# A change to a kernel

A Trainium2 kernel in raw Bass. Each change is traced through the code before it is run; then its result is given, and at the end why.

## The inputs

From the reference program:

~~~python
D_MODEL = 1024
BATCH = 1
SEQ = 512
DEPTH = 1
SSD_HEADDIM = 64
SSD_HEADS = 24
SSD_INNER = SSD_HEADS * SSD_HEADDIM
SSD_GROUPS = 4
SSD_STATE = 128
SSD_CONV = 5
SSD_CHUNK = 128
SSD_BC = 2 * SSD_GROUPS * SSD_STATE
XBC_DIM = SSD_INNER + SSD_BC
S5_GROUP = 16
S5_WIDTH = 768
S5_GROUPS = S5_WIDTH // S5_GROUP
S5_STATE = 64
N_BRANCHES = 2
IN_COLS = SSD_INNER + XBC_DIM + 2 * SSD_HEADS + S5_WIDTH + N_BRANCHES * D_MODEL
SPLITS = (SSD_INNER, SSD_INNER + XBC_DIM, SSD_INNER + XBC_DIM + 2 * SSD_HEADS,
          SSD_INNER + XBC_DIM + 2 * SSD_HEADS + S5_WIDTH)
N_EXPERTS = 16
EXPERT_FF = 2816
CAPACITY_FACTOR = 2
DEEPNORM_ALPHA = (2.0 * DEPTH) ** 0.25
DEEPNORM_BETA = (8.0 * DEPTH) ** -0.25
LN_EPS = 1e-5
RMS_EPS = 1e-5
F32 = jnp.float32
kernel_name = "hybrid_ssd_s5_ec_moe_deepnorm"
~~~

The reference program's inputs, by name, type and shape:

~~~text
x: float32 [1, 512, 1024]
w_in: float32 [1, 1024, 6960]
conv_w: float32 [1, 5, 2560]
conv_b: float32 [1, 2560]
ssd_a_log_f: float32 [1, 24]
ssd_a_log_b: float32 [1, 24]
ssd_dt_bias_f: float32 [1, 24]
ssd_dt_bias_b: float32 [1, 24]
ssd_d: float32 [1, 24]
ssd_norm_g: float32 [1, 1536]
w_out_ssd: float32 [1, 1536, 1024]
s5_a_re_f: float32 [1, 48, 64]
s5_a_im_f: float32 [1, 48, 64]
s5_log_step_f: float32 [1, 48]
s5_a_re_b: float32 [1, 48, 64]
s5_a_im_b: float32 [1, 48, 64]
s5_log_step_b: float32 [1, 48]
s5_b_re: float32 [1, 48, 64, 16]
s5_b_im: float32 [1, 48, 64, 16]
s5_c_re: float32 [1, 48, 16, 64]
s5_c_im: float32 [1, 48, 16, 64]
s5_d: float32 [1, 768]
w_glu_a: float32 [1, 768, 1024]
w_glu_b: float32 [1, 768, 1024]
w_o: float32 [1, 1024, 1024]
ln1_g: float32 [1, 1024]
ln1_b: float32 [1, 1024]
w_router: float32 [1, 1024, 16]
w_e1: float32 [1, 16, 1024, 2816]
w_e3: float32 [1, 16, 1024, 2816]
w_e2: float32 [1, 16, 2816, 1024]
ln2_g: float32 [1, 1024]
ln2_b: float32 [1, 1024]
~~~

## The kernel

This version passes the check below. Parts that the changes do not touch are left out, as marked.

~~~python
from contextlib import ExitStack
import numpy as np
import concourse.bass as bass
from concourse import mybir
F32 = mybir.dt.float32
ALU = mybir.AluOpType
ACT = mybir.ActivationFunctionType
AX = mybir.AxisListType
P = 128
D_MODEL, SEQ = 1024, 512
KT = D_MODEL // P
TT = SEQ // P
HEADS, HEADDIM, GROUPS = 24, 64, 4
HG = HEADS // GROUPS
GI = HG * HEADDIM
INNER = HEADS * HEADDIM
XBC = INNER + 2 * GROUPS * P
CONV = 5
S5_W, S5_K, S5_P = 768, 16, 64
S5_G = S5_W // S5_K
GP = S5_G // 2
T = 4
NC = SEQ // T
PARAMS = 24
QB = 4
NQ = GP // QB
FINE = 16
COL_Z, COL_XBC = 0, INNER
COL_DT = COL_XBC + XBC
COL_U = COL_DT + 2 * HEADS
COL_GA = COL_U + S5_W
COL_GB = COL_GA + D_MODEL
EXPERTS, FF = 16, 2816
CAP = 2 * SEQ // EXPERTS
PAIRS = EXPERTS // 2
BANKS = [(512 * i, min(512, FF - 512 * i)) for i in range(6)]
# ... lines 37 to 42 stand in the diff
TWO_PI = 2 * np.pi
PI_1 = 6.28125
PI_2 = float(np.float32(np.floor((TWO_PI - PI_1) * 2 ** 22) / 2 ** 22))
PI_3 = float(np.float32(TWO_PI - PI_1 - PI_2))
ROUND = 12582912.0
PI_LIM = 3.1415925
class Space:
    def __init__(self, arena, at, end):
        self.arena, self.at, self.end = arena, at, end
    def take(self, *shape, parts=P):
        n = int(np.prod(shape))
        v = self.arena[0:parts, self.at:self.at + n]
        self.at += n
        assert self.at <= self.end, (self.at, self.end)
        if len(shape) > 1:
            names = "abcdef"[:len(shape)]
            v = v.rearrange(f"p ({' '.join(names)}) -> p {' '.join(names)}", **dict(zip(names, shape)))
        return v
class Steps:
    def __init__(self, eng, sem):
        self.eng, self.sem, self.n = eng, sem, 0
    def done(self, ins):
        ins.then_inc(self.sem, 1)
        self.n += 1
        return ins
    def wait(self):
        self.eng.wait_ge(self.sem, self.n)
    def link(self, ins):
        self.done(ins)
        self.wait()
# ... lines 73 to 90 left out
def expert_groups():
    return [g for p in range(PAIRS) for g in [(w, p, j) for w in range(2) for j in range(ROW_BLOCKS)] + [(2, p, j) for j in range(BLOCKS)]]
def ring_places(sizes, start, end, aside):
    at, places, behind = start, [], []
    for u, n in enumerate(sizes):
# ... lines 96 to 105 left out
def encoder(nc, A, out):
    SL = weight_slices()
    GROUPS_E = expert_groups()
    group_at = {g: i for i, g in enumerate(GROUPS_E)}
    unit_size = [2 * FF if g[0] < 2 else BANKS[g[2]][1] // P * D_MODEL for g in GROUPS_E for e in range(2)]
# ... lines 111 to 124 left out
    with ExitStack() as ctx:
        WORDS = 57040
        arena = ctx.enter_context(nc.sbuf_tensor("arena", [P, WORDS], F32))
        ps = ctx.enter_context(nc.psum_tensor("ps", [P, 8, 512], F32))
        def sem(name):
            return ctx.enter_context(nc.semaphore(name))
        C = Space(arena, 0, 2440)
        ident, eps_col = C.take(P), C.take(1)
# ... lines 133 to 154 left out
        S = Space(arena, R.at, s5_end)
        x_nat = S.take(TT, D_MODEL)
# ... lines 157 to 188 left out
        S = Space(arena, R.at, top)
        xs = S.take(TT, INNER)
        bn = S.take(TT, GROUPS * P)
        bT, cT = S.take(GROUPS, SEQ), S.take(GROUPS, SEQ)
        zg_odd, zg_even = S.take(TT, GI), S.take(TT, GI)
        zg = (zg_even, zg_odd)
        ty5 = Space(arena, S.at - TT * GI, top).take(S5_W // P, SEQ)
        st = S.take(2, 2, TT - 1, GI)
        xw = S.take(2, GI)
        ty = S.take(5, GI)
        rms = S.take(2, 4)
        S2 = Space(arena, S.at, top)
        xraw = S2.take(4, SEQ + CONV - 1)
        cacc = S2.take(4, SEQ)
        xc = S2.take(4, SEQ)
        S = Space(arena, S.at, top)
        dmat, emat, gmat = S.take(2, HG, P), S.take(HG, P), S.take(2, HG, P)
        S = Space(arena, S2.at - 4 * SEQ, top)
        rhs_f, rhs_b = S.take(HG, P), S.take(HG, P)
        bc_prod = S.take(SEQ)
        S = Space(arena, late_at, top)
        small_at = S.at
        mix = S.take(TT, D_MODEL)
        mixT = S.take(2, KT, P)
        mix_end = S.at
        aside_at = S.at
        x_res = S.take(TT, D_MODEL)
# ... lines 216 to 221 stand in the diff
        sg_u = S.take(TT, 512)
        tmix = S.take(512)
        m_bank = ((0, 2, 3, 4), (1, 5, 6, 7))
        def x_bank(c, j):
            return 0 if c == TT - 1 and j else 1
        o_bank = ((3, 4), (6, 7))
        acc = x_res
        ASIDE = 7
        unit_place, unit_behind = ring_places(unit_size, ring_at, WORDS, {ASIDE: aside_at})
        S = Space(arena, small_at, mix_end)
        slot_no = S.take(CAP)
        aff, slotv = S.take(TT, EXPERTS), S.take(TT, EXPERTS)
        S3 = Space(arena, S.at, small_at + D_MODEL)
        logit, ex_t = S3.take(TT, EXPERTS), S3.take(TT, EXPERTS)
        sm = S3.take(3, TT)
        top64 = S3.take(2, CAP, parts=EXPERTS)
        threshold = S3.take(1, parts=EXPERTS)
        work = S3.take(2 * P, parts=EXPERTS)
        ones_l, m_le_l = S3.take(P), S3.take(P)
        over = Space(arena, S3.at, mix_end).take(TT, 2, EXPERTS)
        hid = S.take(FF)
        sel, selg = S.take(TT, 2, CAP), S.take(TT, 2, CAP)
        selgT = S.take(TT, P)
        xin = S.take(KT, P)
        ye = hT.rearrange("p a b -> p (a b)")
        names = """b_loaded params_loaded broadcasts_loaded consts_ready xT_ps xT_copied vec_ps u_ps u_copied u_stored u_loaded
        dt_ps dt_abs dt_exp dt_ln da_ready seg_ps seg_exp ls_filled step_exp lr_ready tanh_done theta_ready
        sin_done v_ready w_ready rot_angle rot_sin rot_ready gate_ps gate_copied g_stored sg_loaded bd_ready
        toep_ps toep_built toep_stored toep_loaded wT_ps wT_copied F_ps F_read par_ready conv_tap sel_built
        tab_ready X_ready y5_ps y5_copied y5_stored yT5_loaded ysT_ready slice_used dve_step act_step
        pool_step m_cleared maps_cleared xbc_ps xbc_raw conv_done silu_done nat_ps nat_copied z_ps z_silu
        xw_ready st_ps carried cb_ps segm_ps segm_exp mats_ready dmat_ready bc_ready g_ready yd_ps y_read gate_ready rms_sqrt
        yn_ready yt_ps yt_copied mix_ps mix_sig mix_read glu_done mix_ready mixT_ps mixT_copied wo_ps wo_read
        var_ready std_ready h_ready xres_loaded ln_loaded hT_ps hT_copied wr_loaded logit_ps max_ready
        rexp_done aff_ready affT_ps late_consts threshold_ready threshold_ps over_ready slot_ps wr_scaled rows_ps
        sel_ready xin_ps xin_copied
        selT_ps selT_copied up_ps silu_half hid_ready hidT_ps hidT_copied y_ps ye_copied sc_ps acc_added group_used ln2_var
        ln2_std ln2_rows ln2_scale ln2_scaled ln2_ready ln2_last out_stored""".split()
        sems = {n: sem(n) for n in names}
        x_loaded = [sem(f"x_loaded_{i}") for i in range(TT)]
        slice_loaded = [sem(f"slice_loaded_{i}") for i in range(NW)]
        unit_loaded = [sem(f"unit_loaded_{i}") for i in range(LANDINGS)]
        s = type("Sems", (), sems)
        w_rows = {n: w_dram[n] for n in w_dram}
        group_released, n_used = {}, 0
        for g in GROUPS_E:
            which, p, j = g
            if which < 2 and j == ROW_BLOCKS - 1:
                group_released[g] = (s.up_ps, 6 * (2 * p + which + 1))
            elif which == 2 and j == BLOCKS - 1:
                group_released[g] = (s.y_ps, 2 * (p + 1))
            else:
                n_used += 1
                group_released[g] = (s.group_used, n_used)
        block = ctx.enter_context(nc.Block())
        @block.sync
        def _(sp):
            for c in range(TT):
                sp.dma_start(x_nat[:, c], A["x"][0][P * c:P * c + P]).then_inc(x_loaded[c], 16)
            def released(i):
                if i < FIRST_GATE:
                    return (s.u_ps, U_SLICES[i + 1]) if i < 3 else (s.dt_ps, 1)
                if i < FIRST_XBC:
                    return s.gate_ps, TT * (i - FIRST_GATE + 1)
                if i < FIRST_Z:
                    return s.xbc_ps, 4 * (i - FIRST_XBC + 1)
# ... lines 288 to 293 left out
            def slices(i0, i1):
                for i in range(i0, i1):
                    name, k0, nk, c0, w = SL[i]
                    if i >= NW:
                        sp.wait_ge(*released(i - NW))
                    src = w_rows[name].rearrange("(k p) n -> p k n", p=P)[:, k0:k0 + nk, c0:c0 + w]
                    sp.dma_start(wring[:, i % NW, 0:nk, 0:w], src).then_inc(slice_loaded[i % NW], 16)
            def toeplitz_blocks(q):
                sp.wait_ge(s.toep_built, q + 1)
                sp.dma_start(toep_dram.rearrange("(g j) w -> j g w", j=2 * S5_K)[:, QB * q:QB * q + QB, :],
                             toep.rearrange("p g i k -> p g (i k)")).then_inc(s.toep_stored, 16)
                sp.wait_ge(s.toep_stored, 16 * (q + 1))
                for b in range(2):
                    for t in range(T):
# ... lines 308 to 310 left out
                        sp.dma_start(M[r0:r0 + S5_K, QB * q:QB * q + QB, b * T * S5_K:(b + 1) * T * S5_K], src).then_inc(s.toep_loaded, 16)
            def y_to_dram(q):
                sp.wait_ge(s.y5_copied, q + 1)
                for b in range(2):
                    for t in range(T):
                        r0 = b * T * S5_K + t * S5_K
                        dst = y_dram.rearrange("(g b k) t c -> b t k g c", b=2, k=S5_K)[b, t, :, QB * q:QB * q + QB, :]
                        sp.dma_start(dst, y5[r0:r0 + S5_K].rearrange("p (g c) -> p g c", g=QB)).then_inc(s.y5_stored, 16)
            slices(0, FIRST_GATE + 1)
            sp.dma_start(w_r[:, 0], A["w_router"][0].rearrange("(k p) e -> p k e", p=P)).then_inc(s.wr_loaded, 16)
            sp.wait_ge(s.u_stored, 16 * (S5_W // P))
            for b in range(2):
                for t in range(T):
                    r0 = b * T * S5_K + t * S5_K
                    sp.dma_start(U[r0:r0 + S5_K], u_dram.rearrange("(g b j) s c -> b s j g c", b=2, j=S5_K)[b, t]).then_inc(s.u_loaded, 16)
            slices(FIRST_GATE + 1, FIRST_GATE + 2)
            sp.wait_ge(s.m_cleared, 1)
# ... lines 328 to 337 left out
            sp.wait_ge(s.gate_ready, (GROUPS - 1) * TT)
            sp.wait_ge(s.y5_stored, 16 * 2 * T * NQ)
            sp.dma_start(ty5, y_dram.rearrange("(n p) t c -> p n (t c)", p=P)).then_inc(s.yT5_loaded, 16)
            slices(FIRST_MIX + 1, FIRST_MIX + 2)
            sp.wait_ge(s.yt_copied, 3 * GROUPS * TT)
            sp.wait_ge(s.g_stored, 16 * GATES)
            for half in range(2):
                for j in range(2):
                    sp.dma_start(sg[:, half, j], g_dram[2 * half + j]).then_inc(s.sg_loaded, 16)
            slices(FIRST_MIX + 2, len(SL))
            sp.wait_ge(s.mix_ps, 1)
            sp.dma_start(x_res, A["x"][0].rearrange("(t p) d -> p t d", p=P)).then_inc(s.xres_loaded, 16)
            for i, name in enumerate(("ln1_g", "ln1_b")):
                sp.dma_start(lnrow[:, i, :], A[name][0].partition_broadcast(P)).then_inc(s.ln_loaded, 16)
            w_e = [A["w_e1"][0], A["w_e3"][0], A["w_e2"][0]]
            sp.wait_ge(s.mix_ready, 2 * TT)
            for u, n_ in enumerate(unit_size):
                which, p, j = GROUPS_E[u // 2]
                w = w_e[which][2 * p + u % 2]
                rows = (256 * j, 2) if which < 2 else (BANKS[j][0], BANKS[j][1] // P)
                src = w[rows[0]:rows[0] + P * rows[1]].rearrange("(p k) d -> p (k d)", k=rows[1])
                if u == ASIDE:
                    sp.wait_ge(s.h_ready, TT)
                elif unit_place[u] + n_ > W0 - router_words and unit_behind[u] is None:
                    sp.wait_ge(s.wo_ps, 2 * TT)
                    sp.wait_ge(s.max_ready, TT)
                freed = [v for v in (unit_behind[u], u - LANDINGS) if v is not None and v >= 0]
# ... lines 365 to 372 stand in the diff
            if q >= 1:
                eng.wait_ge(s.bd_ready, q)
            gs = slice(QB * q, QB * q + QB)
            tmp = [x.rearrange("p (g i k) -> p g i k", g=QB, k=S5_K) for x in tmp]
            for d in range(2):
                powers = pt[:, 1, :, 0, gs, 1:] if d == 0 else pt[:, 0, :, 1, gs, 0:T]
                b_re, b_im = (mid2(bbar[:, d, r, gs, :], T) for r in range(2))
                p_re, p_im = (last(powers[:, r], S5_K) for r in range(2))
                o = [wc[:, :, d, r, :].rearrange("p g (i k) -> p g i k", k=S5_K) for r in range(2)]
                for t, (x, y) in enumerate(((p_re, b_re), (p_im, b_im), (p_re, b_im), (p_im, b_re))):
                    n.done(eng.tensor_tensor(tmp[t], x, y, ALU.mult))
                n.wait()
                n.done(eng.tensor_tensor(o[0], tmp[0], tmp[1], ALU.subtract))
                ins = eng.tensor_tensor(o[1], tmp[2], tmp[3], ALU.add)
                if d == 0:
                    n.link(ins)
                else:
                    ins.then_inc(s.w_ready, 1)
                    eng.wait_ge(s.w_ready, q + 1)
                    n.wait()
        @block.gpsimd
        def _(pool):
            n = Steps(pool, s.pool_step)
            n.link(pool.memset(ones, 1.0))
            pool.memset(eps_col, EPS).then_inc(s.consts_ready, 1)
            for m, step, op in ((ident, 1, ALU.is_equal), (m_le, 1, ALU.is_ge), (m_gt, -1, ALU.is_gt), (m_ge, -1, ALU.is_ge), (m_lt, 1, ALU.is_gt)):
# ... lines 399 to 407 left out
            def rotated(out, x, y, ready=None):
# ... lines 409 to 417 left out
                n.wait()
                n.done(pool.tensor_tensor(out[0], out[0], t[0], ALU.subtract))
                ins = pool.tensor_tensor(out[1], out[1], t[1], ALU.add)
                if ready is None:
                    n.link(ins)
                else:
                    ins.then_inc(ready, 1)
                    n.wait()
# ... lines 426 to 447 left out
            powers(fine, 0)
            powers(coarse, FINE.bit_length() - 1)
            for q in range(NQ):
                for d in range(2):
                    tables(q, d)
                    pool.wait_ge(s.tab_ready, 2 * q + d + 1)
                if q + 1 < NQ:
                    maps_tmp = pool_tmp.rearrange("p a b -> p (a b)").rearrange("p (i c) -> p i c", i=4)
                    state_maps(pool, n, [maps_tmp[:, i, :] for i in range(4)], q + 1)
            pool.wait_ge(s.nat_ps, 12)
            for i in range(GROUPS * TT):
                g, c = divmod(i, TT)
                f, b = slice(HG * g, HG * g + HG), slice(HEADS + HG * g, HEADS + HG * g + HG)
                if c == 0:
                    pool.wait_ge(s.silu_done, 17 + g)
                    if g >= 1:
                        pool.wait_ge(s.cb_ps, i)
                    pool.tensor_tensor(bc_prod, bT[:, g, :], cT[:, g, :], ALU.mult).then_inc(s.bc_ready, 1)
                if i >= 1:
                    pool.wait_ge(s.segm_ps, i)
                pool.tensor_tensor(rhs_f, first(m_le, HG), last(da[:, c, f], P), ALU.mult)
                pool.tensor_tensor(rhs_b, first(m_ge, HG), last(da[:, c, b], P), ALU.mult).then_inc(s.mats_ready, 1)
            pool.wait_ge(s.mixT_ps, 2)
            n.link(pool.memset(ones_l, 1.0))
            pool.affine_select(out=m_le_l, in_=ones_l, pattern=[[1, P]], compare_op=ALU.is_ge, fill=0.0, base=0,
                               channel_multiplier=-1).then_inc(s.late_consts, 1)
# ... lines 474 to 481 stand in the diff
            n = Steps(act, s.act_step)
            def f(out, in_, func, **kw):
                return act.activation(out, in_, func, **kw)
            for d, side in enumerate("fb"):
                act.dma_start(par_raw[:, 3 * d, :], A["s5_a_re_" + side][0].rearrange("(g b) p -> g (b p)", b=2)).then_inc(s.params_loaded, 16)
                act.dma_start(par_raw[:, 3 * d + 1, :], A["s5_a_im_" + side][0].rearrange("(g b) p -> g (b p)", b=2)).then_inc(s.params_loaded, 16)
                act.dma_start(ls_raw[:, d, :], A["s5_log_step_" + side][0].rearrange("(g b) -> g b", b=2)).then_inc(s.params_loaded, 16)
            for r, name in enumerate(("s5_c_re", "s5_c_im")):
                for q in range(GP // 8):
                    for b in range(2):
                        act.dma_start(c_nat[:, q, r, b * S5_P:(b + 1) * S5_P],
                                       A[name][0].rearrange("(g b) k p -> b g k p", b=2)[b, 8 * q:8 * q + 8]).then_inc(s.params_loaded, 16)
            act.dma_start(vec_a[0:100], A["conv_w"][0].rearrange("k (t p) -> (k t) p", p=P)).then_inc(s.params_loaded, 16)
            act.dma_start(vec_a[100:120], A["conv_b"][0].rearrange("(t p) -> t p", p=P)).then_inc(s.params_loaded, 16)
            r0 = 0
            for name, rows in (("ssd_norm_g", INNER // P), ("ln1_g", KT), ("ln1_b", KT)):
                act.dma_start(vec_b[r0:r0 + rows], A[name][0].rearrange("(t p) -> t p", p=P)).then_inc(s.params_loaded, 16)
                r0 += rows
            act.dma_start(vec_d, A["s5_d"][0].rearrange("(g j) -> g j", j=2 * S5_K)).then_inc(s.params_loaded, 16)
            for d, side in enumerate("fb"):
                c = slice(d * HEADS, (d + 1) * HEADS)
                act.dma_start(dt_bias[:, c], A["ssd_dt_bias_" + side][0].partition_broadcast(P)).then_inc(s.broadcasts_loaded, 16)
                act.dma_start(a_neg[:, c], A["ssd_a_log_" + side][0].partition_broadcast(P)).then_inc(s.broadcasts_loaded, 16)
            act.dma_start(d_row, A["ssd_d"][0].partition_broadcast(P)).then_inc(s.broadcasts_loaded, 16)
            for r, name in enumerate(("s5_b_re", "s5_b_im")):
                act.dma_start(b_raw[:, r], A[name][0].rearrange("(g b) p k -> (b p) g k", b=2)).then_inc(s.b_loaded, 16)
# ... lines 508 to 510 left out
            f(small[:, 3], small[:, 1], ACT.Tanh, scale=0.5).then_inc(s.tanh_done, 1)
            act.wait_ge(s.theta_ready, 1)
            f(small[:, 5], small[:, 4], ACT.Sin)
            f(small[:, 6], small[:, 4], ACT.Sin, scale=0.5).then_inc(s.sin_done, 1)
            for c in range(S5_W // P):
                act.wait_ge(s.u_ps, c + 1)
                f(uT[:, c, :].rearrange("p (s c) -> p c s", s=T), ps[:, c % 2, :].rearrange("p (c s) -> p c s", s=T),
                  ACT.Copy).then_inc(s.u_copied, 1)
                act.wait_ge(s.u_copied, c + 1)
                act.dma_start(u_dram[P * c:P * (c + 1)], uT[:, c, :].rearrange("p (s c) -> p s c", s=T)).then_inc(s.u_stored, 16)
                if c == 3:
                    act.wait_ge(s.rot_angle, 1)
                    f(rot_flat[1], ang, ACT.Sin)
                    f(ang_half, ang, ACT.Sin, scale=0.5).then_inc(s.rot_sin, 1)
            act.wait_ge(s.dt_abs, 1)
            f(w_end[:, :, :], w_end[:, :, :], ACT.Exp, scale=-1.0).then_inc(s.dt_exp, 1)
            act.wait_ge(s.dt_exp, 1)
            f(w_end[:, :, :], w_end[:, :, :], ACT.Ln, bias=ones[:, 0:1]).then_inc(s.dt_ln, 1)
            act.wait_ge(s.broadcasts_loaded, 80)
            f(a_neg, a_neg, ACT.Exp).then_inc(s.dt_ln, 1)
            def block_diagonal(q):
# ... lines 532 to 539 left out
                for b in range(2):
                    p, c = slice(64 * b, 64 * b + 64), slice(64 * b, 64 * b + 64)
                    for d in range(2):
                        i0 = S5_K if d == 0 else 0
                        f(vbd[p, q % 2, :, d, :, c], vc[p, q % 2, :, d, :, i0:i0 + 64], ACT.Copy)
                        f(wbd[p, :, d, :, c], wc[p, :, d, :, :], ACT.Copy)
                        r = f(bpad[p, :, d, :, S5_K * b:S5_K * b + S5_K],
                              bbar[p, d, :, QB * q:QB * q + QB, :].rearrange("p r g k -> p g r k"), ACT.Copy)
# ... lines 548 to 560 left out
            n.done(f(logit_rows.rearrange("p r e -> p (r e)"), ps[:, 7, 0:2 * EXPERTS], ACT.Copy))
# ... lines 562 to 574 left out
            for q in range(NQ):
                for j in range(QB):
# ... lines 577 to 580 left out
                    f(wT[:, i % 2].rearrange("p a b -> p (a b)"), ps[:, 5 + i % 2, :], ACT.Copy).then_inc(s.wT_copied, 1)
# ... lines 582 to 588 left out
            for b in range(XBC // 512 + 1):
                for j in range(4):
                    i = 4 * b + j
                    if i < 20:
# ... lines 593 to 595 left out
                        f(xraw[:, j, 2:2 + SEQ], ps[:, i % 2, :], ACT.Copy).then_inc(s.xbc_raw, 1)
                for j in range(4):
                    i = 4 * (b - 1) + j
                    if 0 <= i < 16:
# ... lines 600 to 602 left out
                        f(dst, src, ACT.Copy).then_inc(s.nat_copied, 1)
# ... lines 604 to 624 left out
            def dt_matrix(i):
# ... lines 626 to 628 left out
                for j in range(HG):
                    h0 = HG * g + j
                    r = f(dmat[:, i % 2, j, :], m_gt, ACT.Identity, scale=dt_step[:, c, h0:h0 + 1], bias=dtime[:, c, h0:h0 + 1])
                r.then_inc(s.dmat_ready, 1)
            def root(i):
                act.wait_ge(s.gate_ready, i + 1)
                n.link(f(ty[:, 0], ty[:, 3], ACT.Square, accum_out=rms[:, i % 2, 0:1]))
                f(rms[:, i % 2, 1:2], rms[:, i % 2, 0:1], ACT.Sqrt, scale=1.0 / GI, bias=eps_col).then_inc(s.rms_sqrt, 1)
            def y_copied(i):
                g, c = divmod(i, TT)
                act.wait_ge(s.yt_ps, i + 1)
                for j in range(3):
                    f(yT[:, 3 * g + j, P * c:P * c + P], ps[:, 1, P * j:P * (j + 1)], ACT.Copy,
                      scale=norm_g[:, 3 * g + j:3 * g + j + 1]).then_inc(s.yt_copied, 1)
# ... lines 643 to 651 left out
            for i in range(GROUPS * TT):
# ... lines 653 to 662 left out
                elif c == TT - 2:
                    act.wait_ge(s.yT5_loaded, 16)
                    for k in range(S5_W // P):
                        f(ysT[:, k, :].rearrange("p (c s) -> p c s", s=T), ty5[:, k, :].rearrange("p (s c) -> p c s", s=T),
                          ACT.Copy).then_inc(s.ysT_ready, 1)
# ... lines 668 to 676 left out
            def mix_transposed(c):
                for j in range(2):
# ... lines 679 to 681 left out
                    f(mixT[:, c % 2, 4 * j:4 * j + 4, :].rearrange("p a b -> p (a b)"), ps[:, 2 * j, :], ACT.Copy).then_inc(s.mixT_copied, 1)
            def deviation(c):
                act.wait_ge(s.var_ready, c + 1)
                f(mv[:, c, 2:3], mv[:, c, 1:2], ACT.Sqrt, bias=eps_col).then_inc(s.std_ready, 1)
            def x_transposed(c):
                for j in range(2):
# ... lines 688 to 690 left out
                    f(hT[:, 4 * j:4 * j + 4, :].rearrange("p a b -> p (a b)"), ps[:, x_bank(c, j), :], ACT.Copy).then_inc(s.hT_copied, 1)
            def exponents(c):
                act.wait_ge(s.max_ready, c + 1)
                f(ex_t[:, c, :], logit[:, c, :], ACT.Exp, scale=-1.0, bias=sm[:, 0, c:c + 1], accum_out=sm[:, 1, c:c + 1]).then_inc(s.rexp_done, 1)
# ... lines 695 to 705 left out
            def token_columns(p):
                for j in range(2):
                    act.wait_ge(s.xin_ps, 2 * p + j + 1)
                    f(xin[:, 4 * j:4 * j + 4, :].rearrange("p a b -> p (a b)"), ps[:, j, :], ACT.Copy).then_inc(s.xin_copied, 1)
            def first_token_columns():
                act.wait_ge(s.xin_ps, 1)
                f(xin[:, 0:2, :].rearrange("p a b -> p (a b)"), ps[:, 6, 0:2 * P], ACT.Copy).then_inc(s.xin_copied, 1)
                act.wait_ge(s.xin_ps, 2)
                n.link(f(xin[:, 2:6, :].rearrange("p a b -> p (a b)"), ps[:, 7, :], ACT.Copy))
                f(xin[:, 6:8, :].rearrange("p a b -> p (a b)"), ps[:, 6, 0:2 * P], ACT.Copy).then_inc(s.xin_copied, 1)
            def gated(p):
                for i, (c0, w) in enumerate(BANKS):
                    act.wait_ge(s.up_ps, 12 * p + i + 1)
                    f(hid[:, c0:c0 + w], ps[:, i, 0:w], ACT.Silu).then_inc(s.silu_half, 1)
            def hidden_columns(p, banks):
                for i in banks:
                    c0, w = BANKS[i]
                    act.wait_ge(s.hidT_ps, 6 * p + i + 1)
                    f(hid[:, c0:c0 + w], ps[:, i, 0:w], ACT.Copy).then_inc(s.hidT_copied, 1)
            def expert_rows(p):
                for j in range(2 if p + 1 < PAIRS else 1):
                    act.wait_ge(s.y_ps, 2 * p + j + 1)
                    if p >= 1:
                        act.wait_ge(s.sc_ps, 2 * TT * p)
                    f(ye[:, 512 * j:512 * j + 512], ps[:, 6 + j, :], ACT.Copy).then_inc(s.ye_copied, 1)
            first_token_columns()
            for p in range(PAIRS):
                gated(p)
                hidden_columns(p, range(6))
                if p == 0:
                    act.wait_ge(s.up_ps, 12)
                    for i, name in enumerate(("ln2_g", "ln2_b")):
                        act.dma_start(lnrow[:, i, :], A[name][0].partition_broadcast(P)).then_inc(s.ln_loaded, 16)
                act.wait_ge(s.selT_ps, p + 1)
                f(selgT.rearrange("p a b -> p (a b)"), ps[:, 2, :], ACT.Copy).then_inc(s.selT_copied, 1)
# ... lines 741 to 753 stand in the diff
                return pe.matmul(out, lhsT, rhs, start=a, stop=z)
            used = [0]
            def slice_wait():
                i = used[0]
                pe.wait_ge(slice_loaded[i % NW], 16 * (i // NW + 1))
                used[0] += 1
                return wring[:, i % NW]
            def before(m, c):
                sigmoids, products = (0, 3), (1, 2, 4, 5)
                if m in sigmoids:
                    return s.mix_sig, sigmoids.index(m) * TT + c + 1
                return s.mix_read, products.index(m) * TT + c + 1
            pe.wait_ge(s.consts_ready, 7)
            for i in range(2 * TT):
                c, j = divmod(i, 2)
                pe.wait_ge(x_loaded[c], 16)
                if i >= 2:
                    pe.wait_ge(s.xT_copied, i - 1)
                for k in range(4):
                    r = pe.transpose(ps[:, i % 2, P * k:P * k + P], x_nat[:, c, P * (4 * j + k):P * (4 * j + k + 1)], ident)
                r.then_inc(s.xT_ps, 1)
            def parameters_transposed():
                pe.wait_ge(s.params_loaded, 16 * PARAMS)
                pe.wait_ge(s.ls_filled, 1)
                for r in range(2):
# ... lines 779 to 818 left out
            for i, (m, c0) in enumerate(((m_le, 0), (m_ge, H), (m_gt, 0), (m_lt, H))):
# ... lines 820 to 1107 left out
            def gather(p):
                pe.wait_ge(s.sel_built, p + 1)
                for j in range(2):
                    pe.wait_ge(s.hidT_copied, 6 * (p - 1) + j + 1)
# ... lines 1112 to 1114 left out
            def up(p, which):
                for j in range(ROW_BLOCKS):
# ... lines 1117 to 1120 left out
                    for k in (2 * j, 2 * j + 1):
                        for i, (c0, n_) in enumerate(BANKS):
                            if k == 0 and which:
                                pe.wait_ge(s.silu_half, 6 * p + i + 1)
# ... lines 1125 to 1127 left out
                            if k == KT - 1:
                                r.then_inc(s.up_ps, 1)
                    if j < ROW_BLOCKS - 1:
                        r.then_inc(s.group_used, 1)
                    if j == 1 and which == 0 and p:
                        scatter(p - 1)
            def turn(p):
                for i, (c0, w) in enumerate(BANKS):
                    pe.wait_ge(s.hid_ready, 6 * p + i + 1)
                    block = hid[:, c0:c0 + w].rearrange("q (p k) -> q k p", k=w // P)
                    for t in range(w // P):
                        r = pe.transpose(ps[:, i, P * t:P * t + P], block[:, t, :], ident)
                    r.then_inc(s.hidT_ps, 1)
            def down(p, blocks):
                for j in blocks:
                    pe.wait_ge(s.hidT_copied, 6 * p + j + 1)
                    w = weights((2, p, j))
                    c0, last_t = BANKS[j][0], BANKS[j][1] // P - 1
                    for t in range(last_t + 1):
                        for n_ in range(2):
                            for e in range(2):
                                r = mm(ps[64 * e:64 * e + 64, 6 + n_, :], hid[:, c0 + P * t + 64 * e:c0 + P * t + 64 * e + 64],
                                       w[e][:, 1024 * t + 512 * n_:1024 * t + 512 * n_ + 512], j == 0 and t == 0, j == BLOCKS - 1 and t == last_t)
                            if j == BLOCKS - 1 and t == last_t:
                                r.then_inc(s.y_ps, 1)
                    if j < BLOCKS - 1:
                        r.then_inc(s.group_used, 1)
            def scatter(p):
                for k in range(2 * TT):
                    c, j = divmod(k, 2)
                    if k < 2:
                        pe.wait_ge(s.ye_copied, 2 * p + 2)
                    else:
                        pe.wait_ge(s.acc_added, 2 * TT * p + k - 1)
                    mm(ps[:, 6 + k % 2, :], selgT[:, c, :], ye[:, 512 * j:512 * j + 512], True, True).then_inc(s.sc_ps, 1)
            def gates_transposed(p):
                pe.wait_ge(s.sel_ready, p + 1)
                pe.wait_ge(s.hidT_copied, 6 * p + 3)
                for k in range(TT):
                    r = pe.transpose(ps[:, 2, P * k:P * k + P], selg[:, k].rearrange("p a b -> p (a b)"), ident)
                r.then_inc(s.selT_ps, 1)
            def sums_so_far(c):
                for j in range(2):
                    mm(ps[:, 2 * c + j, :], ident, acc[:, c, 512 * j:512 * j + 512], True, False)
            first_gather(range(3))
            for p in range(PAIRS):
                pe.wait_ge(s.xin_copied, 2 * p + 2 if p else 1)
                if p:
                    pe.wait_ge(s.selT_copied, p)
# ... lines 1177 to 1179 left out
                if p:
                    pe.wait_ge(s.acc_added, 2 * TT * p)
                down(p, range(3))
                gates_transposed(p)
                if p + 1 < PAIRS:
                    gather(p + 1)
                else:
                    pe.wait_ge(s.hidT_copied, 6 * PAIRS)
                    pe.wait_ge(s.selT_copied, PAIRS)
# ... lines 1189 to 1191 left out
            pe.wait_ge(s.ye_copied, 2 * PAIRS)
            for c in range(TT):
                if c == TT - 1:
                    sums_so_far(c)
                for j in range(2):
                    mm(ps[:, 2 * c + j, :], selgT[:, c, :], ye[:, 512 * j:512 * j + 512], False, True).then_inc(s.sc_ps, 1)
        @block.vector
        def _(dve):
            n = Steps(dve, s.dve_step)
            tt, ts, stt = dve.tensor_tensor, dve.tensor_scalar, dve.scalar_tensor_tensor
            def reduce_phase(out, x, k, tmp, ready=None):
                n.link(ts(k, x, 1.0 / TWO_PI, ROUND, ALU.mult, ALU.add))
                n.link(ts(k, k, -ROUND, None, ALU.add))
                n.link(stt(tmp, k, -PI_1, x, ALU.mult, ALU.add))
                n.link(stt(out, k, -PI_2, tmp, ALU.mult, ALU.add))
                n.link(stt(tmp, k, -PI_3, out, ALU.mult, ALU.add))
# ... lines 1208 to 1213 left out
            def cmul(o_re, o_im, a_re, a_im, b_re, b_im, t):
# ... lines 1215 to 1218 left out
                tt(o_re, t[0], t[1], ALU.subtract)
                n.link(tt(o_im, t[2], t[3], ALU.add))
            def maps(q):
# ... lines 1222 to 1228 left out
                for d in range(2):
# ... lines 1230 to 1233 left out
                    for t, (x, y) in enumerate(((p_re, c_re), (p_im, c_im), (p_re, c_im), (p_im, c_re))):
                        n.done(tt(tv[t], x, y, ALU.mult))
                    n.wait()
                    n.done(tt(out[:, :, d, 0, :].rearrange("p g (i k) -> p g i k", k=S5_K), tv[0], tv[1], ALU.subtract))
                    ins = stt(out[:, :, d, 1, :], tv[2].rearrange("p g i k -> p g (i k)"), -1.0,
                               tv[3].rearrange("p g i k -> p g (i k)"), ALU.mult, ALU.subtract)
                    if d == 0:
                        n.link(ins)
                    else:
                        ins.then_inc(s.v_ready, 1)
                        n.wait()
# ... lines 1245 to 1262 left out
            n.done(tt(eye2, ident[0:32, 0:16], ident[0:32, 16:32], ALU.add))
            dve.tensor_copy(par.rearrange("p a b c -> p (a b c)"), ps[:, 4, 0:6 * GP]).then_inc(s.par_ready, 1)
            dve.wait_ge(s.par_ready, 1)
            n.wait()
# ... lines 1267 to 1274 left out
            n.link(ts(v(10), v(3), -1.0, 1.0, ALU.mult, ALU.add))
            n.link(dve.reciprocal(v(11), v(10)))
            n.link(stt(v(12), v(3), 2.0, v(11), ALU.mult, ALU.mult))
            n.link(ts(v(13), v(12), 1.0, None, ALU.add))
            dve.wait_ge(s.sin_done, 1)
            n.link(stt(v(14), v(6), 2.0, v(6), ALU.mult, ALU.mult))
            n.link(ts(v(15), v(14), -1.0, 1.0, ALU.mult, ALU.add))
            n.link(tt(v(16), v(12), v(15), ALU.mult))
            n.done(tt(v(17), v(16), v(14), ALU.subtract))
# ... lines 1284 to 1287 left out
            n.link(tt(v(22), v(20), v(21), ALU.add))
            n.done(dve.reciprocal(v(23), v(22)))
            n.done(ts(v(24), a_im, -1.0, None, ALU.mult))
            n.wait()
# ... lines 1292 to 1294 left out
            n.wait()
# ... lines 1296 to 1310 left out
            n.wait()
# ... lines 1312 to 1326 left out
            n.wait()
# ... lines 1328 to 1331 left out
            n.link(stt(rot_flat[0], ang_half, -2.0, ang_half, ALU.mult, ALU.mult))
            ts(rot_flat[0], rot_flat[0], 1.0, None, ALU.add).then_inc(s.rot_ready, 1)
# ... lines 1334 to 1336 left out
            n.link(tt(dtime, ps[:, 5, 0:TT * 2 * HEADS].rearrange("p (c h) -> p c h", c=TT), first(dt_bias, TT), ALU.add))
            stt(w_end, dtime, -1.0, dtime, ALU.mult, ALU.max).then_inc(s.dt_abs, 1)
            dve.wait_ge(s.dt_ln, 2)
            n.link(stt(dtime, dtime, 0.0, w_end, ALU.max, ALU.add))
            dve.scalar_tensor_tensor(da, dtime, -1.0, first(a_neg, TT), ALU.mult, ALU.mult).then_inc(s.da_ready, 1)
            def toeplitz_rows(q):
# ... lines 1343 to 1349 left out
                n.link(tt(o[:, :, T - 1, :], k[:, 1, :, T - 1, :], d_diag[:, QB * q:QB * q + QB, :], ALU.add))
                tt(o[:, :, T - 1, :], o[:, :, T - 1, :], k[:, 0, :, 0, :], ALU.add).then_inc(s.toep_built, 1)
            def recur(q, d):
# ... lines 1353 to 1365 left out
                tt(zr, zr, t1, ALU.add)
                tt(zi, zi, t2, ALU.subtract).then_inc(s.F_read, 1)
                dve.wait_ge(s.F_read, 2 * q + d + 1)
                for g in range(QB):
                    decay = modulus[:, d, QB * q + g:QB * q + g + 1].to_broadcast([P, NC])
                    n.done(dve.tensor_tensor_scan(sr[:, g], decay, zr[:, g], 0.0, ALU.mult, ALU.add))
                    n.done(dve.tensor_tensor_scan(si[:, g], decay, zi[:, g], 0.0, ALU.mult, ALU.add))
                n.wait()
# ... lines 1374 to 1378 left out
                for r, (x, y, op) in enumerate(((zr, t1, ALU.subtract), (zi, t2, ALU.add))):
# ... lines 1380 to 1384 left out
            for q in range(NQ):
                if q + 1 < NQ:
                    maps(q + 1)
                if q == 0:
                    dve.wait_ge(s.seg_exp, 1)
                    n.done(tt(w_end, w_end, dtime, ALU.mult))
                    n.done(tt(dt_step, dtime[:, :, HEADS:], dtime[:, :, 0:HEADS], ALU.subtract))
# ... lines 1392 to 1398 left out
            for b in range(XBC // 512):
                n.wait()
                for j in range(4):
                    i = 4 * b + j
                    for k in range(CONV):
                        if k == 0:
# ... lines 1405 to 1407 left out
                            r = ts(cacc[:, j], xraw[:, j, 0:SEQ], conv_w[:, i, 0:1], conv_b[:, i:i + 1], ALU.mult, ALU.add)
                        else:
                            dve.wait_ge(s.conv_tap, (CONV - 1) * i + k)
                            r = stt(cacc[:, j], xraw[:, j, k:k + SEQ], conv_w[:, i, k:k + 1], cacc[:, j], ALU.mult, ALU.add)
                        r.then_inc(s.conv_tap if k < CONV - 1 else s.conv_done, 1)
            n.wait()
# ... lines 1414 to 1424 left out
            def carry(g, j):
                for d, c in ((0, j), (1, TT - 1 - j)):
# ... lines 1427 to 1429 left out
                    if j:
# ... lines 1431 to 1434 left out
                        tt(to, to, ps[:, 6 + d, 0:GI], ALU.add).then_inc(s.carried, 1)
# ... lines 1436 to 1438 left out
            def mixing_matrix(i):
# ... lines 1440 to 1445 left out
                n.done(stt(diag_x[:, i % 2], dtime[:, c, HEADS + HG * g:HEADS + HG * g + HG], ps[:, 4, P:P + 1],
                           d_row[:, HG * g:HG * g + HG], ALU.mult, ALU.add))
# ... lines 1448 to 1463 left out
            for i in range(GROUPS * TT):
# ... lines 1465 to 1479 left out
                n.wait()
                for y in ([y1] if c >= 1 else []) + ([y2] if c < TT - 1 else []):
                    n.link(tt(y0, y0, y, ALU.add))
                tt(y0, y0, ps[:, 5, 0:GI], ALU.add).then_inc(s.y_read, 1)
# ... lines 1484 to 1492 left out
            for hf in range(2):
# ... lines 1494 to 1501 left out
                for c in range(TT):
# ... lines 1503 to 1509 left out
                    tt(o, o, tmix, ALU.add).then_inc(s.mix_ready, 1)
            def moments(x, c, ready):
                for j in range(2):
                    n.done(dve.bn_stats(stats[:, j, :], x[:, 512 * j:512 * j + 512]))
                n.wait()
                dve.bn_aggr(mv[:, c, 0:2], stats).then_inc(ready, 1)
            def centred(x, out, c):
                n.link(stt(out, x, mv[:, c, 0:1], lnrow[:, 0, :], ALU.subtract, ALU.mult))
            def normed(out, c):
                return stt(out, out, mv[:, c, 3:4], lnrow[:, 1, :], ALU.mult, ALU.add)
            def residual(c, j):
                dve.wait_ge(s.wo_ps, 2 * c + j + 1)
                stt(x_res[:, c, 512 * j:512 * j + 512], x_res[:, c, 512 * j:512 * j + 512], ALPHA,
                    ps[:, o_bank[c % 2][j], :], ALU.mult, ALU.add).then_inc(s.wo_read, 1)
            def logits(c):
                lg = logit[:, c, :]
                dve.wait_ge(s.logit_ps, c + 1)
                n.link(stt(lg, logit_rows[:, 0, :], mv[:, c, 0:1], ps[:, 5, EXPERTS * c:EXPERTS * c + EXPERTS], ALU.mult, ALU.subtract))
                n.link(stt(lg, lg, mv[:, c, 3:4], logit_rows[:, 1, :], ALU.mult, ALU.subtract))
# ... lines 1529 to 1542 left out
            def deviation_inverse(c):
                dve.wait_ge(s.std_ready, c + 1)
                n.link(dve.reciprocal(mv[:, c, 3:4], mv[:, c, 2:3]))
            dve.wait_ge(s.xres_loaded, 16)
            dve.wait_ge(s.ln_loaded, 32)
            n.wait()
# ... lines 1549 to 1578 left out
            n.link(tt(slotv, over[:, :, 0, :], over[:, :, 1, :], ALU.add))
            dve.wait_ge(s.late_consts, 2)
            def selection(p):
                numbers = slot_no.unsqueeze(1).unsqueeze(1).to_broadcast([P, TT, 2, CAP])
                if p >= 1:
                    dve.wait_ge(s.xin_ps, 2 * p)
                    dve.wait_ge(s.selT_ps, p)
                tt(sel, numbers, last(slotv[:, :, 2 * p:2 * p + 2], CAP), ALU.is_equal).then_inc(s.sel_built, 1)
                dve.wait_ge(s.sel_built, p + 1)
                tt(selg, sel, last(aff[:, :, 2 * p:2 * p + 2], CAP), ALU.mult).then_inc(s.sel_ready, 1)
            def hidden(p):
                for i, (c0, w) in enumerate(BANKS):
                    dve.wait_ge(s.silu_half, 6 * p + i + 1)
                    dve.wait_ge(s.up_ps, 12 * p + 6 + i + 1)
                    o = hid[:, c0:c0 + w]
                    tt(o, o, ps[:, i, 0:w], ALU.mult).then_inc(s.hid_ready, 1)
            def accumulate(p):
                for k in range(2 * TT):
                    c, j = divmod(k, 2)
                    o = acc[:, c, 512 * j:512 * j + 512]
                    dve.wait_ge(s.sc_ps, 2 * TT * p + k + 1)
                    if p:
                        r = tt(o, o, ps[:, 6 + k % 2, :], ALU.add)
                    else:
                        r = stt(o, h[:, c, 512 * j:512 * j + 512], ALPHA, ps[:, 6 + k % 2, :], ALU.mult, ALU.add)
                    r.then_inc(s.acc_added, 1)
            selection(0)
            for p in range(PAIRS):
                if p:
                    accumulate(p - 1)
                hidden(p)
                if p + 1 < PAIRS:
                    selection(p + 1)
            dve.wait_ge(s.y_ps, 2 * PAIRS)
# ... lines 1613 to 1628 stand in the diff
            dve.wait_ge(s.ln2_scale, TT)
            normed(acc[:, TT - 1, :], TT - 1).then_inc(s.ln2_last, 1)
NAMES = ["x", "w_in", "conv_w", "conv_b", "ssd_a_log_f", "ssd_a_log_b", "ssd_dt_bias_f", "ssd_dt_bias_b", "ssd_d",
         "ssd_norm_g", "w_out_ssd", "s5_a_re_f", "s5_a_im_f", "s5_log_step_f", "s5_a_re_b", "s5_a_im_b", "s5_log_step_b",
         "s5_b_re", "s5_b_im", "s5_c_re", "s5_c_im", "s5_d", "w_glu_a", "w_glu_b", "w_o", "ln1_g", "ln1_b", "w_router",
         "w_e1", "w_e3", "w_e2", "ln2_g", "ln2_b"]
def kernel(**inputs):
    import concourse.bacc as bacc
    from concourse.bass_utils import run_bass_kernel_spmd
    nc = bacc.Bacc("TRN2", target_bir_lowering=False, num_devices=1, dynamic_dma_scratch_size=1024)
    arrays = {f"in_{n}": np.ascontiguousarray(inputs[n]) for n in NAMES}
    aps = {n: nc.dram_tensor(f"in_{n}", arrays[f"in_{n}"].shape, F32, kind="ExternalInput").ap() for n in NAMES}
    out = nc.dram_tensor("out", (1, SEQ, D_MODEL), F32, kind="ExternalOutput").ap()
    encoder(nc, aps, out)
    return run_bass_kernel_spmd(nc, [arrays], core_ids=[0]).results[0]["out"]
~~~

## The check

Each version is built for the chip and then run in the instruction-level simulator with its race detector on. The run must end, and the outputs must be finite and agree with the reference within bounds. A version can fail by a data race, a semaphore race, a deadlock, NaN or inf, wrong values, a read of memory that it has not written, or a refusal by the build. The simulator fills memory that was never written with NaN and refuses most reads of bytes that still belong to an earlier tile. The race detector takes semaphore waits and drains, with what follows from them, as order. Queue order serves between TensorE's matmuls and transposes, except in the row-tile case below; on another engine it does not order a compute instruction's write after an earlier compute instruction's read, whatever the distance. It also counts as data races, when nothing orders them, two engines on one PSUM bank and 32-partition quadrant, reads included; two matmuls from different row tiles of one tiling mode into one bank and quadrant; and two Pool instructions in which different Q7 cores both read or both write the same 16 partitions, the cores being counted from each operand's start partition. A wait on an engine's compute instruction covers its earlier compute instructions. Most reads of SBUF or PSUM bytes last written under another tensor's name are refused, padding included.

## Change 1, to the kernel above

~~~diff
--- before.py
+++ after.py
@@ -37,6 +37,7 @@
 ROW_BLOCKS = KT // 2
 BLOCKS = len(BANKS)
 LANDINGS = 12
+LAST_ORDER = (0, 2, 1, 3)
 U_SLICES = (0, 1, 4, 6)
 ALPHA = 2.0 ** 0.25
 EPS = 1e-5
@@ -216,6 +217,7 @@
         lnrow = S.take(2, D_MODEL)
         h = S.take(TT, D_MODEL)
         stats, mv = S.take(2, 6), S.take(TT, 4)
+        row_sums = S.take(TT, 3)
         hT = S.take(KT, P)
         ring_at = S.at
         sg = S.take(2, 2, TT, 512)
@@ -365,8 +367,8 @@
                 if freed:
                     sp.wait_ge(*group_released[GROUPS_E[max(freed) // 2]])
                 sp.dma_start(arena[:, unit_place[u]:unit_place[u] + n_], src).then_inc(unit_loaded[u % LANDINGS], 16)
-            for c in range(TT):
-                sp.wait_ge(*((s.ln2_ready, c + 1) if c < TT - 1 else (s.ln2_last, 1)))
+            for i, c in enumerate(LAST_ORDER):
+                sp.wait_ge(*((s.ln2_ready, i + 1) if i < TT - 1 else (s.ln2_last, 1)))
                 sp.dma_start(out[0][P * c:P * c + P], acc[:, c, :]).then_inc(s.out_stored, 16)
             sp.wait_ge(s.out_stored, 16 * TT)
         def state_maps(eng, n, tmp, q):
@@ -474,8 +476,8 @@
             pool.iota(slot_no, pattern=[[1, CAP]], base=1, channel_multiplier=0,
                       allow_small_or_imprecise_dtypes=True).then_inc(s.late_consts, 1)
             pool.wait_ge(s.ln_loaded, 64)
-            for c in range(TT - 1):
-                pool.wait_ge(s.ln2_scaled, c + 1)
+            for i, c in enumerate(LAST_ORDER[:-1]):
+                pool.wait_ge(s.ln2_scaled, i + 1)
                 pool.tensor_tensor(acc[:, c, :], acc[:, c, :], lnrow[:, 1, :], ALU.add).then_inc(s.ln2_ready, 1)
         @block.scalar
         def _(act):
@@ -741,13 +743,27 @@
                 if p + 1 < PAIRS:
                     token_columns(p + 1)
                 expert_rows(p)
-            for c in range(TT):
-                act.wait_ge(s.ln2_var, c + 1)
+            def last_deviation(c):
+                act.wait_ge(s.ln2_var, c // 2 + 1)
                 f(mv[:, c, 2:3], mv[:, c, 1:2], ACT.Sqrt, bias=eps_col).then_inc(s.ln2_std, 1)
-                if c < TT - 1:
-                    act.wait_ge(s.ln2_rows, 2 * c + 2)
-                    act.wait_ge(s.ln2_scale, c + 1)
-                    f(acc[:, c, :], acc[:, c, :], ACT.Copy, scale=mv[:, c, 3:4]).then_inc(s.ln2_scaled, 1)
+            def last_moments(c):
+                act.wait_ge(s.sc_ps, 2 * TT * (PAIRS - 1) + 2 * c + 2)
+                x = ps[:, 2 * c:2 * c + 2, :].rearrange("p a b -> p (a b)")
+                n.link(f(hid[:, 0:D_MODEL], x, ACT.Identity, accum_out=row_sums[:, c, 0:1]))
+                n.link(f(row_sums[:, c, 1:2], row_sums[:, c, 0:1], ACT.Copy, scale=-1.0 / D_MODEL))
+                n.link(f(hid[:, D_MODEL:2 * D_MODEL], x, ACT.Square, bias=row_sums[:, c, 1:2], accum_out=row_sums[:, c, 2:3]))
+                f(mv[:, c, 2:3], row_sums[:, c, 2:3], ACT.Sqrt, scale=1.0 / D_MODEL, bias=eps_col).then_inc(s.ln2_std, 1)
+            def last_scaled(c):
+                act.wait_ge(s.ln2_rows, 2 * LAST_ORDER.index(c) + 2)
+                act.wait_ge(s.ln2_scale, LAST_ORDER.index(c) + 1)
+                f(acc[:, c, :], acc[:, c, :], ACT.Copy, scale=mv[:, c, 3:4]).then_inc(s.ln2_scaled, 1)
+            last_deviation(0)
+            last_moments(1)
+            last_scaled(0)
+            last_deviation(2)
+            last_moments(3)
+            last_scaled(2)
+            last_scaled(1)
         @block.tensor
         def _(pe):
             def mm(out, lhsT, rhs, a, z):
@@ -1613,16 +1629,20 @@
             dve.wait_ge(s.sc_ps, 2 * TT * (PAIRS - 1))
             dve.tensor_copy(ye[:, 512:1024], ps[:, 7, :]).then_inc(s.ye_copied, 1)
             dve.wait_ge(s.ln_loaded, 64)
-            for c in range(TT):
-                for j in range(2):
-                    dve.wait_ge(s.sc_ps, 2 * TT * (PAIRS - 1) + 2 * c + j + 1)
-                    n.done(dve.bn_stats(stats[:, j, :], ps[:, 2 * c + j, :]))
-                n.wait()
-                dve.bn_aggr(mv[:, c, 0:2], stats).then_inc(s.ln2_var, 1)
-                dve.wait_ge(s.ln2_var, c + 1)
+            for i, c in enumerate(LAST_ORDER):
+                if c % 2 == 0:
+                    for j in range(2):
+                        dve.wait_ge(s.sc_ps, 2 * TT * (PAIRS - 1) + 2 * c + j + 1)
+                        n.done(dve.bn_stats(stats[:, j, :], ps[:, 2 * c + j, :]))
+                    n.wait()
+                    dve.bn_aggr(mv[:, c, 0:2], stats).then_inc(s.ln2_var, 1)
+                    dve.wait_ge(s.ln2_var, c // 2 + 1)
+                else:
+                    dve.wait_ge(s.ln2_std, c + 1)
                 for j in range(2):
                     o = slice(512 * j, 512 * j + 512)
-                    stt(acc[:, c, o], ps[:, 2 * c + j, :], mv[:, c, 0:1], lnrow[:, 0, o], ALU.subtract, ALU.mult).then_inc(s.ln2_rows, 1)
+                    mean, op = (mv[:, c, 0:1], ALU.subtract) if c % 2 == 0 else (row_sums[:, c, 1:2], ALU.add)
+                    stt(acc[:, c, o], ps[:, 2 * c + j, :], mean, lnrow[:, 0, o], op, ALU.mult).then_inc(s.ln2_rows, 1)
                 dve.wait_ge(s.ln2_std, c + 1)
                 dve.reciprocal(mv[:, c, 3:4], mv[:, c, 2:3]).then_inc(s.ln2_scale, 1)
             dve.wait_ge(s.ln2_rows, 2 * TT)
~~~

### Trace

1. The diff, in order.
   - Constant `LAST_ORDER = (0, 2, 1, 3)`.
   - New tile `row_sums = S.take(TT, 3)`, 12 words after `mv`. It moves `hT`, `ring_at`, `sg`, `sg_u` and `tmix` up by 12 words.
   - sync: output order 0, 2, 1, 3 on `ln2_ready` and `ln2_last`.
   - gpsimd: beta add in order 0, 2, 1 on `ln2_scaled`.
   - scalar: the single loop becomes `last_deviation`, `last_moments` and `last_scaled`. It touches `hid`, `row_sums`, `mv`, banks 2, 3, 6, 7, `ln2_std` and `ln2_scaled`.
   - vector: even chunks keep `bn_stats`; odd chunks take their mean from `row_sums`. It touches banks 0 to 7, `ln2_var`, `ln2_rows` and `ln2_scale`.

2. Space. Growth is 48 bytes. `late_at`, `top` and most of `ring_places` are left out, so no total can be formed. `take` asserts its end, and `unit_place` and `unit_behind` are recomputed from the moved `ring_at`. The stream of units still begins only after `mix_ready` reaches 8, so the moved `sg` and `tmix` have been read by then. `ASIDE` starts at `aside_at`, which does not move, and its 5632 words cover `x_res` (4096) and 1536 words of `lnrow`. That stops short of `row_sums`, which lies past `h`, `stats` and `mv`. Nothing printed breaks.

3. Can the semaphore counts deadlock? ACT runs deviation(0), moments(1), scaled(0), deviation(2), moments(3), scaled(2), scaled(1).
   - `ln2_std` goes 1 (c=0), 2 (c=1), 3 (c=2), 4 (c=3), so `c + 1` is right for every chunk, although DVE visits them as 0, 2, 1, 3.
   - DVE i=0, c=0: `ln2_var` reaches 1, rows 2, waits std 1, scale 1.
   - ACT after moments(1): scaled(0) needs rows 2 and scale 1, both available without any later ACT work.
   - DVE i=1, c=2: `ln2_var` 2 (waits `c // 2 + 1` = 2), rows 4, waits std 3. ACT deviation(2) needs var 2, which is met.
   - ACT moments(3) needs only `sc_ps`.
   - DVE i=2, c=1: waits std 2, rows 6, scale 3. i=3, c=3: waits std 4, rows 8, scale 4.
   - ACT scaled(2) needs rows 4 and scale 2; scaled(1) needs rows 6 and scale 3.
   
   No wait points backwards in a ring.

4. Are the `sc_ps` thresholds right? Base is 2·4·7 = 56. The last scatter increments in order c=0: 57, 58; c=1: 59, 60; c=2: 61, 62; c=3: 63, 64. moments(1) waits 56+2+2 = 60 and moments(3) waits 56+6+2 = 64. Banks 2, 3 and 6, 7 hold complete sums at those values. Matmuls complete in program order, as the Trainium skill states under "TensorE: Matmul & The Clock Gate", so the earlier `sums_so_far` writes are covered too.

5. Is there a bank conflict between ACT and DVE? ACT reads banks 2 and 3 in Identity and Square while DVE may be on 0, 1, 4 or 5. DVE touches 2 and 3 only after `ln2_std` 2. That increment is on the Sqrt, issued after `n.link` waited for the Square. For c=3, DVE touches 6 and 7 after std 4, again behind the linked Square. DVE's earlier `tensor_copy` from bank 7 increments `ye_copied`, which PE awaits before the scatters, hence before `sc_ps` 64. PE may still write 4 to 7 while ACT reads 2 and 3; those are other banks. The bank question is settled by these waits.

6. Does `hid` as scratch race? Columns 0 to 2047 of 2816 are written. The last readers are the `down` matmuls of pair 7 on PE, issued before the scatters; ACT's wait on `sc_ps` 60 covers them. DVE's `hid` accesses precede `hid_ready`, which PE awaited before `turn`. moments(3) rewrites the same columns as moments(1), but both earlier writes were linked. Nothing reads the scratch afterwards.

7. `row_sums` and `mv`. Column 0 is written by `accum_out` and linked; column 1 is its copy scaled by -1/1024, linked; column 2 is the Square accumulation, linked, before Sqrt reads it. DVE reads column 1 after std `c + 1`. `mv[:, c, 2:3]` is written by ACT alone; its old LN1 read by DVE precedes DVE work that ACT has long waited behind through the `hid_ready` and `hidT_ps` chain. `mv[:, c, 3:4]` is rewritten by DVE after waits that chain through its later `ye_copied` increment and PE. No byte is read before a writer of this name.

8. Are the operands legal? One ACT instruction reads two adjacent banks, 1024 fp32 from PSUM; the Trainium skill's "Advanced Engine Details and Errata" says trn2 may read several banks in one instruction. Each `stt` has one PSUM tensor input, its scalar is a [P, 1] SBUF pointer, and `lnrow` is in SBUF. `accum_out` and a pointer bias are already used forms.

9. Are the numbers right? Odd chunks compute (x + (-mean))·g. Variance is the sum of (x - mean)² times 1/1024, plus eps under Sqrt, then the reciprocal. This is the two-pass form and agrees with `bn_aggr` up to rounding.

10. `acc` order. DVE's rows for c=1 overwrite what `sums_so_far(1)` read. DVE already waited `sc_ps` 62 for c=2. For c=3 it inherits 64 through ACT's std 4. scaled(c) waits for both halves, and scale covers the reciprocal. Pool's i-th wait matches ACT's scaled order 0, 2, 1, and sync's `ln2_ready` 1, 2, 3 match Pool's order. The tail normalises c=3 after rows 8 and scale 4, then raises `ln2_last`, which sync awaits at i=3, c=3.

11. `stats` reuse. The c=2 `bn_stats` overwrites what `bn_aggr` for c=0 read; DVE waited `ln2_var` 1 in between. Odd chunks do not touch `stats`.

12. Weighing. No fault stands in the printed lines. The riskiest new access is ACT's Square read of banks 2, 3 and 6, 7 against DVE's row pass over the same banks; it is closed by `n.link` before the Sqrt and DVE's `dve.wait_ge(s.ln2_std, c + 1)`. The remaining doubt is the 12-word shift against left-out layout lines. The forecast is a pass.

Verdict before the run: it passes the check (chance of passing: 88 in 100).

### Result

The version passed the check. It also gave the right result on a Trainium2 chip.

## Why change 1 passed

A near version failed with a data race:

~~~text
PsumBankConflict: PSUM bank conflict (core 0): Activation READ(ps) and the earlier DVE READ(ps) both use PSUM bank 2, partitions 0-31, and nothing orders them: the earlier instruction is DVE instruction #1067 and engine Activation is only synchronized with DVE instructions through #1063.
[cut]
~~~

From that version to this one (the hunks that bear on the fault; 6 others are left out):

~~~diff
--- before.py
+++ after.py
@@ -750,11 +751,10 @@
                 x = ps[:, 2 * c:2 * c + 2, :].rearrange("p a b -> p (a b)")
                 n.link(f(hid[:, 0:D_MODEL], x, ACT.Identity, accum_out=row_sums[:, c, 0:1]))
-                f(row_sums[:, c, 1:2], row_sums[:, c, 0:1], ACT.Copy, scale=-1.0 / D_MODEL).then_inc(s.ln2_mean, 1)
-                act.wait_ge(s.ln2_mean, c // 2 + 1)
+                n.link(f(row_sums[:, c, 1:2], row_sums[:, c, 0:1], ACT.Copy, scale=-1.0 / D_MODEL))
                 n.link(f(hid[:, D_MODEL:2 * D_MODEL], x, ACT.Square, bias=row_sums[:, c, 1:2], accum_out=row_sums[:, c, 2:3]))
                 f(mv[:, c, 2:3], row_sums[:, c, 2:3], ACT.Sqrt, scale=1.0 / D_MODEL, bias=eps_col).then_inc(s.ln2_std, 1)
             def last_scaled(c):
-                act.wait_ge(s.ln2_rows, 2 * c + 2)
-                act.wait_ge(s.ln2_scale, c + 1)
+                act.wait_ge(s.ln2_rows, 2 * LAST_ORDER.index(c) + 2)
+                act.wait_ge(s.ln2_scale, LAST_ORDER.index(c) + 1)
                 f(acc[:, c, :], acc[:, c, :], ACT.Copy, scale=mv[:, c, 3:4]).then_inc(s.ln2_scaled, 1)
             last_deviation(0)
@@ -1639,5 +1639,5 @@
                     dve.wait_ge(s.ln2_var, c // 2 + 1)
                 else:
-                    dve.wait_ge(s.ln2_mean, c // 2 + 1)
+                    dve.wait_ge(s.ln2_std, c + 1)
                 for j in range(2):
                     o = slice(512 * j, 512 * j + 512)
~~~

The easiest place to break was chunk 1, where ACT and DVE read the same PSUM banks. `last_moments(1)` reads `ps[:, 2 * c:2 * c + 2, :]`, banks 2 and 3, in the Identity and again in the Square. DVE's row pass reads `ps[:, 2 * c + j, :]`, the same banks.

In this version DVE runs `dve.wait_ge(s.ln2_std, c + 1)` before that pass. For c = 1 the value 2 comes from the Sqrt in `last_moments(1)`, issued only after `n.link` has waited for the Square. ACT has then finished with banks 2 and 3. For c = 3, value 4 does the same for banks 6 and 7.

The near version let DVE go at `dve.wait_ge(s.ln2_mean, c // 2 + 1)`. That increment sat on the Copy before the Square, so nothing ordered the Square against DVE's row pass. The message reports an Activation READ and an earlier DVE READ (#1067) on bank 2, partitions 0-31. The pair is likely that Square and the first `stt` of chunk 1.

The deciding rule is in the check and on the PSUM skill page: two engines on one bank and quadrant must be ordered, reads against reads included.

The trace in hindsight. The forecast was right, and step 5 decided it: it tied DVE's reads of banks 2, 3 and 6, 7 to `ln2_std` values 2 and 4, raised behind the linked Square. The near version's message confirms that this was the place at risk. Recounted: `sc_ps` 60 and 64, the `ln2_std` values 1 to 4 and the 12-word growth all hold. Step 2 rested partly on left-out layout lines; the pass settles that the 12-word shift fits and breaks nothing in the check. The chip run gave the right result too.

To carry over. When a statistic moves to ACT and DVE reads the same PSUM banks afterwards, check that DVE's wait counts an increment that covers ACT's last read of those banks (one on that read or on a later ACT compute instruction, for example), not merely one raised when the value DVE needs is ready.
